# A change to a kernel

A Trainium2 kernel in raw Bass. Each change is traced through the code before it is run; then its result is given, and at the end why.

## The inputs

From the reference program:

~~~python
D_MODEL = 2048
BATCH = 1
SEQ = 256
DEPTH = 1
CTX_LEN = 256
GRID_W = 64
GLA_HEADS = 4
GLA_V_WIDTH = D_MODEL // 2
GLA_K_WIDTH = GLA_V_WIDTH // 2
GLA_HEAD_K = GLA_K_WIDTH // GLA_HEADS
GLA_HEAD_V = GLA_V_WIDTH // GLA_HEADS
GLA_GATE_RANK = 16
GLA_GATE_TEMP = 16.0
GLA_CHUNK = 64
HY_WIDTH = D_MODEL // 2
HY_EMB_DIM = 33
HY_FILTER_HIDDEN = 64
HY_N_INNER = 2
HY_FAST_DECAY = 0.3
HY_SLOW_DECAY = 1.5
HY_DECAY_TARGET = 1e-2
FFN_HIDDEN = ((8 * D_MODEL // 3 + 255) // 256) * 256
NORM_EPS = 1e-6
IN_SIZES = (GLA_K_WIDTH, GLA_K_WIDTH, GLA_V_WIDTH, GLA_GATE_RANK, GLA_GATE_RANK,
            GLA_V_WIDTH, 3 * HY_WIDTH, 2 * D_MODEL)
IN_WIDTH = sum(IN_SIZES)
IN_OFFSETS = tuple(sum(IN_SIZES[:i + 1]) for i in range(len(IN_SIZES) - 1))
CTX_COL_START = IN_SIZES[0]
CTX_COL_END = sum(IN_SIZES[:5])
kernel_name = "hybrid_gla_hyena_dit_layer"
~~~

The reference program's inputs, by name, type and shape:

~~~text
x: float32 [1, 256, 2048]
c: float32 [1, 2048]
ctx: float32 [1, 256, 2048]
c_ctx: float32 [2048]
w_ada: float32 [1, 2048, 12288]
b_ada: float32 [1, 12288]
norm_pre_mix: float32 [1, 2048]
norm_post_mix: float32 [1, 2048]
norm_pre_ffn: float32 [1, 2048]
norm_post_ffn: float32 [1, 2048]
w_in: float32 [1, 2048, 10272]
gla_wg_f: float32 [1, 16, 512]
gla_bg_f: float32 [1, 512]
gla_wg_b: float32 [1, 16, 512]
gla_bg_b: float32 [1, 512]
gla_norm: float32 [1, 256]
hy_short_w: float32 [1, 3, 3072]
hy_short_b: float32 [1, 3072]
hy_emb_w: float32 [1, 33, 64]
hy_emb_b: float32 [1, 64]
hy_mlp_w: float32 [1, 2, 64, 64]
hy_mlp_b: float32 [1, 2, 64]
hy_freq: float32 [1, 3, 64]
hy_out_w: float32 [1, 64, 2048]
hy_skip: float32 [1, 1024]
p_gla: float32 [1, 1024, 2048]
p_hy: float32 [1, 1024, 2048]
w_out: float32 [1, 2048, 2048]
ffn_gate: float32 [1, 2048, 5632]
ffn_up: float32 [1, 2048, 5632]
ffn_down: float32 [1, 5632, 2048]
~~~

## The kernel

This version passes the check below. Parts that the changes do not touch are left out, as marked.

~~~python
import math
from contextlib import ExitStack
import numpy as np
import concourse.bass as bass
from concourse import mybir
D, SEQ, CTX = 2048, 256, 256
HEADS, DK, DV, RANK = 4, 128, 256, 16
KW_, VW_ = HEADS * DK, HEADS * DV
CHUNK, TEMP = 64, 16.0
HY, EMB, HID = 1024, 33, 64
FFN = 5632
EPS = 1e-6
P = 128
KD = D // P
C_Q, C_K, C_V, C_LR = 0, KW_, 2 * KW_, 2 * KW_ + VW_
C_G = C_LR + 2 * RANK
C_ZH = C_G + VW_
C_MG = C_ZH + 3 * HY
K_ID, K_ONE, K_TRI, K_TRC, K_REL, K_FWD = 0, 128, 256, 640, 896, 1408
K_SEL = K_FWD + 1024
K_END = K_SEL + 32
def layer(nc, x, c, ctxt, c_ctx, w_ada, b_ada, n_pre_mix, n_post_mix, n_pre_ffn, n_post_ffn, w_in,
# ... lines 23 to 27 left out
    MUL, ADD, SUB = ALU.mult, ALU.add, ALU.subtract
    es = ExitStack()
    with es:
        def sem(name):
            return es.enter_context(nc.semaphore(name))
        KB = 1024
        O_RAW, O_HI, O_A2, O_ACC, O_GB = 0, 32 * KB, 48 * KB, 56 * KB, 64 * KB
        O_HX, O_RC, O_M, O_C = 72 * KB, 104 * KB, 136 * KB, 192 * KB
        O_COL = O_C + K_END * 4
# ... lines 37 to 42 left out
        def at(name, off, shape, dt=f32):
            return nc.alloc_sbuf_tensor_at(name, shape, dt, offset=BASE + off)
# ... lines 45 to 49 left out
        acc = at("acc", O_ACC, [P, D])
        grow = at("grow", O_GB, [P, D])
# ... lines 52 to 55 left out
        win = at("win", O_HX + 8 * KB, [P, 2, HY])
        filt_e = at("filt_e", O_HX + 16 * KB, [P, 2, HY])
        filt_o = at("filt_o", O_HX + 24 * KB, [P, 2, HY])
        filt_f = at("filt_f", O_RC + 8 * KB, [P, HY])
# ... lines 60 to 66 stand in the diff
        hdn = at("hdn", O_C + K_TRI * 4 + 2048, [HID, 2, 256])
        junk = at("junk", O_GB, [P, D])
        hdt = at("hdt", O_RAW + 20 * KB, [HID, 4, 256])
        ztile = at("ztile", O_RAW + 24 * KB, [EMB, 256])
        embw = at("embw", O_RAW + 25 * KB, [EMB, HID])
        mlpw = at("mlpw", O_RAW + 25 * KB + 256, [HID, 2, HID])
# ... lines 73 to 111 left out
        pa = at("pa", O_M + 38 * KB, [P, 2, SEQ])
# ... lines 113 to 119 left out
        hf = at("hf", O_M, [P, FFN // P, SEQ])
        ft = at("ft", O_M + 44 * KB, [P, 4, 512])
# ... lines 122 to 124 left out
        cp = at("cp", O_C, [P, K_END])
        col1 = at("col1", O_COL, [P, P])
        col2 = at("col2", O_COL + 512, [P, 112])
        modc = at("modc", O_COL + 960, [P, 6, KD])
# ... lines 129 to 134 left out
        ones = cp[:, K_ONE:K_ONE + P]
# ... lines 136 to 141 left out
        B_SH1, B_SC1, B_SH2, B_SC2, N_MIX, N_FFN = 32, 48, 64, 80, 96, 112
        G_NORM, SH_W, SH_B, SKIP, L_B, L_F = 0, 2, 74, 98, 106, 109
        ps = es.enter_context(nc.psum_tensor("ps", [P, 4096], f32))
        def bank(b, n=1):
            return ps[:, 512 * b:512 * (b + n)]
# ... lines 147 to 153 stand in the diff
        s_rms, s_norm = sem("s_rms"), sem("s_norm")
        s_lrw, s_tri = sem("s_lrw"), sem("s_tri")
        s_win = sem("s_win")
        ada_in = [sem(f"ada_in{i}") for i in range(3)]
        ada_mm, ada_rows = sem("ada_mm"), sem("ada_rows")
        ada_cols, ada_mod = sem("ada_cols"), sem("ada_mod")
        turned, evt_done, hx_done = sem("turned"), sem("evt_done"), sem("hx_done")
        flt_pe, flt_dve = sem("flt_pe"), sem("flt_dve")
        spec_pe, spec_act = sem("spec_pe"), sem("spec_act")
        kv_pe, kv_ev = sem("kv_pe"), sem("kv_ev")
        s_id, s_vec1 = sem("s_id"), sem("s_vec1")
        t_sem = {e: sem(f"start_{e}") for e in "pda"}
        w_in_s = [sem(f"w_in{i}") for i in range(RING)]
        hi_done, lo_done, mm_done = sem("hi_done"), sem("lo_done"), sem("mm_done")
        ev_act, ev_dve, gate_done = sem("ev_act"), sem("ev_dve"), sem("gate_done")
        x_sem = {e: sem(f"step_{e}") for e in "pda"}
        a2_in = [sem(f"a2_in{i}") for i in range(2)]
        a2_done = sem("a2_done")
        s_wgz, s_kks, s_kkl, s_inv = sem("s_wgz"), sem("s_kks"), sem("s_kkl"), sem("s_inv")
# ... lines 173 to 182 stand in the diff
        y_sq, y_row, y_sum = sem("y_sq"), sem("y_row"), sem("y_sum")
        s_out = sem("s_out")
        c_act, c_dve, c_pe = sem("c_act"), sem("c_dve"), sem("c_pe")
        NKV = 24
        GROUPS = ([("q", i, 4) for i in range(2)] + [("g", i, 4) for i in range(4)]
# ... lines 188 to 190 left out
        UNITS = [(None, "kv", u % 3, u // 3, False) for u in range(NKV)]
        UNITS += [(n, kind, i, q, q == cnt - 1) for n, (kind, i, cnt) in enumerate(GROUPS)
                  for q in range(cnt)]
        NM = len(UNITS)
        NG = FFN // 256
# ... lines 196 to 210 left out
        STEPS = [("lrsum", 0, 25, "apd"), ("decay", 1, 30, "pad"), ("ctxw", 0, 32, "pad"),
                 ("ctxs", 0, 34, "pa"), ("decay", 0, 37, "pad"), ("kstate", 0, 39, "pad"),
                 ("kturn", 0, 41, "pad")]
        for h in range(HEADS):
# ... lines 215 to 226 stand in the diff
        def steps_at(u):
            return [n for n, s in enumerate(STEPS) if s[2] == u]
        def upto(table, engine, n):
            return sum(engine in s[-1] for s in table[:n + 1])
        def enter_step(eng, me, table, sems, n):
            order = table[n][-1]
            k = order.index(me)
            for e in (order[:k] if k else "pda"):
# ... lines 235 to 254 stand in the diff
        block = es.enter_context(nc.Block())
# ... lines 256 to 268 left out
        def _(sp):
# ... lines 270 to 276 stand in the diff
                             ).then_inc(s_vec1, 16)
# ... lines 278 to 281 left out
            def ada_load(n):
                if n >= 3:
                    sp.wait_ge(ada_mm, n - 2)
                for c_ in range(2):
                    sp.dma_start(ada_raw[n % 3][:, :, 256 * c_:256 * (c_ + 1)],
                                 ada[:, 4 * (n % 4):4 * (n % 4) + 4, c_,
# ... lines 288 to 303 stand in the diff
                for g_ in range(3):
                    weight_load(3 * b + 3 + g_)
# ... lines 306 to 328 left out
            for t in range(2):
                for hh in range(2):
                    sp.wait_ge(e_dve, 1 + 2 * t + hh)
                    sp.dma_start(out[P * t:P * (t + 1), 1024 * hh:1024 * (hh + 1)],
                                 yo[:, t, 1024 * hh:1024 * (hh + 1)]).then_inc(s_out, 16)
            sp.wait_ge(s_out, 64)
        @block.gpsimd
# ... lines 336 to 341 stand in the diff
            pool.dma_start(cp[:, K_TRI:K_FWD], k_pack[:, K_TRI:K_FWD]).then_inc(s_tri, 16)
# ... lines 343 to 347 left out
            def a2_load(a):
                if a >= 2:
                    pool.wait_ge(a2_done, a - 1)
                r = a % 32
                c0 = D * A2_CHUNK[a // 32] + 1024 * (r % 2)
# ... lines 353 to 381 stand in the diff
        def _(act):
            mine = [0]
            def link(ins):
                mine[0] += 1
                ins.then_inc(c_act, 1)
                act.wait_ge(c_act, mine[0])
            act.wait_ge(s_zero, 1)
            for v, r0, nr in ((gla_norm, G_NORM, 2), (sh_w, SH_W, 72), (sh_b, SH_B, 24),
                              (skip, SKIP, 8)):
                act.dma_start(vrow2[r0:r0 + nr, :], v.rearrange("a (r n) -> (a r) n", n=P)
# ... lines 392 to 401 stand in the diff
                if name == "turn":
                    act.wait_ge(s_zero, 3)
                    nc.scalar.activation(cs, col1[:, 0:2 * KD].rearrange("p (a k) -> p a k", a=2),
                                         ACT.Silu).then_inc(done, 1)
                else:
                    nc.scalar.activation(hdn[:, i % 2, :], hdt[:, 3, :], ACT.Sin).then_inc(done, 1)
            def square(t):
                act.wait_ge(s_ctx if t >= 2 else s_x, 16)
                link(nc.scalar.activation(junk[:], toks[:, t, :], ACT.Square,
                                          accum_out=st[:, t:t + 1]))
            def cut_high(uu):
                act.wait_ge(w_in_s[uu % RING], 16 * (uu // RING + 1))
                if uu >= 4:
                    unit_done(act, uu - 4)
                nc.scalar.activation(hi[:, uu % 4, :], raw[:, uu % RING, :], ACT.Copy
                                     ).then_inc(hi_done, 1)
# ... lines 418 to 422 left out
            def modulate(k):
                act.wait_ge(turned, k + 1)
                act.wait_ge(ada_mod, k // 2 + 1)
                for s_ in range(2):
                    ins = nc.scalar.activation(
                        toks[:, 2 * s_:2 * s_ + 2, P * k:P * (k + 1)],
                        bank(4 + k % 2)[:, 256 * s_:256 * (s_ + 1)].rearrange("p (t n) -> p t n", t=2),
                        ACT.Identity, bias=modc[:, 2 + s_, k:k + 1], scale=modc[:, s_, k:k + 1])
                ins.then_inc(evt_done, 1)
            def spectrum(m):
                act.wait_ge(spec_pe, m + 1)
                i, k, half = m // 4, m // 2 % 2, m % 2
# ... lines 435 to 477 stand in the diff
                b = banks_of(n)
# ... lines 479 to 563 left out
            nc.scalar.activation(st[:, 24:26], st[:, 22:24], ACT.Sqrt, bias=eps[:, 0:1],
                                 scale=1.0 / D).then_inc(j_act, 1)
            for uu in (NM + 2, NM + 3):
# ... lines 567 to 572 stand in the diff
                                     bias=modc[:, 5, j:j + 1], scale=modc[:, 4, j:j + 1]
# ... lines 574 to 633 left out
        def _(dve):
            mine = [0]
            V = nc.vector
            def link(ins):
                mine[0] += 1
                ins.then_inc(c_dve, 1)
                dve.wait_ge(c_dve, mine[0])
# ... lines 641 to 643 left out
            def start_step(name, i=0):
# ... lines 645 to 658 left out
                elif name == "sine":
# ... lines 660 to 668 left out
                    link(V.scalar_tensor_tensor(hdt[:, 0, :], hdt[:, 1, :], -TWO_PI[1],
                                                hdt[:, 2, :], MUL, ADD))
                    link(V.scalar_tensor_tensor(hdt[:, 2, :], hdt[:, 1, :], -TWO_PI[2],
# ... lines 672 to 694 stand in the diff
                    ins = V.tensor_scalar(toks[:, t, cols], toks[:, t, cols], st[:, 8 + t:9 + t],
                                          None, MUL)
                ins.then_inc(s_norm, 1)
            def columns(b):
                dve.wait_ge(ada_cols, b + 1)
                m = bank(6)[:, 0:8].rearrange("p (h k v) -> p h v k", h=2, v=2)
                kt_ = slice(2 * b, 2 * b + 2)
                V.tensor_tensor(modc[:, 2:4, kt_], m[:, 0], modb[:, 0, :, kt_], ADD)
                link(V.tensor_tensor(modc[:, 0:2, kt_], m[:, 1], modb[:, 1, :, kt_], ADD))
                V.tensor_tensor(modc[:, 0:2, kt_], modc[:, 0:2, kt_], modb[:, 2, :, kt_], MUL
# ... lines 705 to 710 stand in the diff
                high, low = (hxc[:, :, k, c0:c0 + 256].rearrange("p s (t n) -> p s t n", t=2)
                             for c0 in (0, 256))
                link(V.tensor_copy(high, src))
                V.tensor_tensor(low, src, high.bitcast(f32), SUB).then_inc(hx_done, 1)
            def kv_evac(b, idx):
                p = 12 * b + idx
                g_, s_, t = idx // 4, idx // 2 % 2, idx % 2
# ... lines 718 to 725 stand in the diff
                dst = part
                if b == NB - 1:
# ... lines 728 to 733 left out
            def unit_low(uu):
                dve.wait_ge(hi_done, uu + 1)
                cut_low(uu)
            start_step("turn", 0)
            start_step("turn", 1)
            for i in range(3):
                start_step("sine", i)
# ... lines 741 to 771 stand in the diff
                dve.wait_ge(ev_act, n + 1)
# ... lines 773 to 823 left out
            def a2(a):
                r = a % 32
                dve.wait_ge(a2_in[a % 2], 16 * (a // 2 + 1))
                src, dst = a2raw[:, a % 2, :], acc[:, 1024 * (r % 2):1024 * (r % 2 + 1)]
# ... lines 828 to 837 stand in the diff
                    V.scalar_tensor_tensor(dst, src, cs[:, 0, r // 2:r // 2 + 1], dst, MUL, ADD
                                           ).then_inc(a2_done, 1)
            def step(n):
                name, i, _, order = STEPS[n]
                enter_step(dve, "d", STEPS, x_sem, n)
                done = x_sem["d"]
                if name == "lrsum":
                    V.memset(lr[32:33, :], 1.0)
                    V.tensor_copy(lr[0:32, :], bank(0)[0:32, :]).then_inc(done, 1)
# ... lines 847 to 857 stand in the diff
                elif name == "row":
                    dve.wait_ge(s_row[1], 16)
                    V.tensor_tensor(grow[:], grow[:], acc[:], MUL).then_inc(done, 1)
# ... lines 861 to 966 left out
            dve.wait_ge(j_dve, 4)
# ... lines 968 to 976 stand in the diff
                cols = slice(1024 * k, 1024 * (k + 1))
# ... lines 978 to 983 stand in the diff
                    dve.wait_ge(hi_done, NM + j // 4 + 1)
                    cut_low(NM + j // 4)
                dve.wait_ge(n_act, j + 1)
                if j == 0:
                    dve.wait_ge(mm_done, NM)
# ... lines 989 to 1022 stand in the diff
                    hf[:, bass.ds(it * 4 + kt_i, 1), :].rearrange("p a n -> p (a n)")
# ... lines 1024 to 1040 left out
            def finish_tile(t):
# ... lines 1042 to 1048 left out
                dve.wait_ge(y_row, 2 * t + 2)
                for half in range(2):
# ... lines 1051 to 1056 stand in the diff
            scaled_row(0, 1)
            finish_tile(0)
# ... lines 1059 to 1062 left out
        def _(pe):
            mm, turn = nc.tensor.matmul, nc.tensor.transpose
            def start_step(name, i=0):
                enter_step(pe, "p", START, t_sem, startno(name, i))
# ... lines 1067 to 1096 stand in the diff
                for t in range(2):
                    ins = mm(bank(7), fwd[:, t, 256 * k + P * i:256 * k + P * (i + 1)],
                             src[:, t, 512 * half:512 * (half + 1)], start=(t == 0), stop=(t == 1))
                ins.then_inc(spec_pe, 1)
            def ada_unit(n):
                pe.wait_ge(ada_in[n % 3], 32 * (n // 3 + 1))
                if n >= 4 and n % 4 == 0:
                    pe.wait_ge(ada_mod, n // 4)
                for q in range(4):
                    ins = mm(bank(6)[32 * q:32 * q + 32, :], csp[:, 4 * (n % 4) + q, :],
                             ada_raw[n % 3][:, q, :], start=(n % 4 == 0), stop=(n % 4 == 3),
                             tile_position=(0, 32 * q))
                ins.then_inc(ada_mm, 1)
            def columns(b):
                pe.wait_ge(ada_rows, b + 1)
                for r in range(4):
                    ins = mm(bank(6)[:, 2 * r:2 * r + 2], modrow[:, P * r:P * (r + 1)], sel[:, 0:2],
                             start=True, stop=True)
                ins.then_inc(ada_cols, 1)
# ... lines 1116 to 1144 left out
            def kv_piece(b, idx):
# ... lines 1146 to 1157 stand in the diff
                n, kind, i, q, _ = UNITS[uu]
                b = banks_of(n)
                if q == 0:
                    if n >= 2:
                        pe.wait_ge(ev_dve, n - 1)
                        pe.wait_ge(ev_act, n - 1)
# ... lines 1164 to 1170 stand in the diff
                        k = 4 * q + kq
# ... lines 1172 to 1189 left out
            def step(n):
                name, i, _, order = STEPS[n]
                enter_step(pe, "p", STEPS, x_sem, n)
                done = x_sem["p"]
                if name == "lrsum":
                    pe.wait_ge(kv_ev, 12 * NB)
# ... lines 1196 to 1205 stand in the diff
                                     stop=True)
# ... lines 1207 to 1301 left out
                elif name == "idft":
                    pe.wait_ge(s_inv, 16)
                    for k in range(4):
                        ch = 4 * i + k
                        for m in range(4):
                            ins = mm(ps[:, 256 * k:256 * (k + 1)],
# ... lines 1308 to 1325 stand in the diff
            columns(0)
            for b in range(NB):
# ... lines 1328 to 1331 left out
                for idx in range(12):
                    kv_piece(b, idx)
                    for what in AFTER[b].get(idx, ""):
                        if what == "a":
                            ada_unit(nth_unit(b, idx))
                        elif what == "t":
                            turn_tokens(2 * b + 2)
# ... lines 1339 to 1363 stand in the diff
                        pe.wait_ge(n_dve, 4 * q + kq + 1)
                    for t in range(2):
                        ins = tile_products(4 * k + 2 * up + t, NM + j, 256 * kq + P * t, hx2,
                                            4 * q + kq, q == kq == 0, 4 * q + kq == KD - 1)
                ins.then_inc(mm_done, 1)
# ... lines 1369 to 1382 left out
            for j in range(2, 8):
                ffn_unit(j)
# ... lines 1385 to 1393 stand in the diff
                    pe.wait_ge(hs_lo, (kt_i + 1) if it is None else it * 4 + (kt_i + 1))
                    for half in range(2):
                        uu = NM + NF + 2 * kt_i + half
                        pe.wait_ge(lo_done, (uu + 1) if it is None else it * 8 + (uu + 1))
                        for t in range(2):
                            for s in range(2):
                                ins = token_products(4 * t + 2 * half + s, hs, t, kt_i % 4,
# ... lines 1401 to 1407 stand in the diff
            down(range(FFN // P - 4, FFN // P - 2))
# ... lines 1409 to 1456 left out
    win = np.exp(-tt * deltas[None, :]).astype(f)
# ... lines 1458 to 1489 left out
~~~

## The check

Each version is built for the chip and then run in the instruction-level simulator with its race detector on. The run must end, and the outputs must be finite and agree with the reference within bounds. A version can fail by a data race, a semaphore race, a deadlock, NaN or inf, wrong values, a read of memory that it has not written, or a refusal by the build. The simulator fills memory that was never written with NaN and refuses most reads of bytes that still belong to an earlier tile.

## Change 1, to the kernel above

~~~diff
--- before.py
+++ after.py
@@ -60,7 +60,7 @@
         filt_b = at("filt_b", O_RC + 12 * KB, [P, HY])
         kk = at("kk", O_RC + 16 * KB, [P, 2, 2, HY])
         toks = at("toks", O_M + 16 * KB, [P, 4, D])
-        outw = at("outw", O_A2, [HID, D])
+        outw = at("outw", O_RC + 24 * KB, [HID, D])
         modrow = at("modrow", O_EVC, [P, 512])
         lrq = at("lrq", O_EVC, [P, 512])
         lrw = at("lrw", O_C + K_TRI * 4, [P, KD, 32])
@@ -147,7 +147,7 @@
         def halves(b, part):
             return bank(b, 2).rearrange("p (t h n) -> p t h n", t=2, h=2)[:, :, part, :]
         kk_dram = nc.dram_tensor("kk_dram", [P, 4 * HY], f32, kind="Internal").ap()
-        s_const = sem("s_const")
+        s_emb, s_fwd = sem("s_emb"), sem("s_fwd")
         s_vec = sem("s_vec")
         s_zero = sem("s_zero")
         s_x, s_ctx = sem("s_x"), sem("s_ctx")
@@ -173,10 +173,11 @@
         s_row = [sem(f"s_row{i}") for i in range(4)]
         s_x1 = sem("s_x1")
         j_act, j_dve, j_pe = sem("j_act"), sem("j_dve"), sem("j_pe")
+        j_cols, j_mod = sem("j_cols"), sem("j_mod")
         j_sum, j_xn, w_sq = sem("j_sum"), sem("j_xn"), sem("w_sq")
         n_pe, n_act, n_dve = sem("n_pe"), sem("n_act"), sem("n_dve")
         f_act, f_add, f_up = sem("f_act"), sem("f_add"), sem("f_up")
-        f_silu, f_dve = sem("f_silu"), sem("f_dve")
+        f_silu, f_dve, s_grow = sem("f_silu"), sem("f_dve"), sem("s_grow")
         hs_hi, hs_lo = sem("hs_hi"), sem("hs_lo")
         e_act, e_dve = sem("e_act"), sem("e_dve")
         y_done = sem("y_done")
@@ -215,12 +216,11 @@
             STEPS += [("cum", h, 43 + 8 * h, "pad"), ("score", h, 46 + 8 * h, "pd"),
                       ("mix", h, 49 + 8 * h, "pa")]
         STEPS += [("sumsq", 0, 76, "pda"), ("onorm", 0, 78, "d"), ("onorm", 1, 80, "d"),
-                  ("onorm", 2, 82, "d"), ("onorm", 3, 84, "d"), ("uturn", 0, 87, "pa"),
-                  ("red", 0, 89, "pd")]
-        STEPS += [("dft", i, 93 + 5 * i, "pd") for i in range(4)]
-        STEPS += [("red", 1, 110, "pd"), ("idft", 0, 114, "pd"), ("idft", 1, 118, "pd"),
-                  ("cut", 0, 124, "d"), ("cut", 1, 130, "d"), ("red", 2, 150, "pd"),
-                  ("row", 0, 154, "d")]
+                  ("onorm", 2, 82, "d"), ("onorm", 3, 84, "d"), ("uturn", 0, 87, "pa")]
+        STEPS += [("dft", i, 93 + 5 * i, "pd") for i in range(3)]
+        STEPS += [("red", 0, 106, "pd"), ("dft", 3, 108, "pd"), ("idft", 0, 114, "pd"),
+                  ("idft", 1, 118, "pd"), ("cut", 0, 124, "d"), ("cut", 1, 130, "d"),
+                  ("red", 1, 152, "pd"), ("row", 0, 158, "d")]
         PLACE = {(0, 0): 0, (0, 2): 1, (1, 1): 2, (1, 2): 3, (0, 1): 4, (1, 0): 5}
         def stepno(name, i=0):
             return next(n for n, s in enumerate(STEPS) if s[:2] == (name, i))
@@ -235,20 +235,21 @@
                 v = upto(table, e, n if k else n - 1)
                 if v and (k or e != me):
                     eng.wait_ge(sems[e], v)
-        A2_CHUNK = [3, 4, 2, 5]
-        A2_AT = ([27 + int(1.8 * a) for a in range(32)] + [92 + int(0.5 * a) for a in range(32)]
-                 + [112 + int(1.1 * a) for a in range(32)] + [158 + int(1.95 * a) for a in range(32)])
+        A2_CHUNK = [3, 2, 4, 5]
+        A2_AT = ([27 + int(2.45 * a) for a in range(32)] + [110 + int(1.25 * a) for a in range(32)]
+                 + [162 + int(1.6 * a) for a in range(32)])
         def a2_at(u):
             return [a for a, v in enumerate(A2_AT) if v == u]
         START = [("turn", 0, "pda"), ("turn", 1, "pd")]
-        START += [("sine", i, "pda") for i in range(3)] + [("filt", 0, "pd")]
+        START += [("sine", i, "pda") for i in range(3)]
         def startno(name, i=0):
             return next(n for n, s in enumerate(START) if s[:2] == (name, i))
         NB = 8
-        AFTER = [{2: "a", 4: "a", 3: "t", 7: "a", 9: "a", 10: "c"} for _ in range(2)]
+        AFTER = [{1: "a", 3: "at", 5: "a", 8: "a", 9: "c"}, {0: "a", 1: "at", 3: "a", 6: "a", 8: "c"}]
         AFTER += [{0: "a", 1: "at", 2: "a", 5: "a", 7: "c"} for _ in range(NB - 3)] + [{}]
-        SPEC_AFTER = {1: {0: 0, 3: 1, 5: 2, 8: 3}, 2: {0: 4, 3: 5, 6: 6, 8: 7}}
-        FILT_AFTER = {0: {0: 0, 2: 1, 4: 2, 6: 3}}
+        MOD_AT = [9, 8] + [7] * (NB - 3)
+        FILT_AFTER = [{1: 0, 4: 1, 7: 2, 10: 3}, {0: 4, 2: 5, 4: 6, 6: 7}] + [{}] * (NB - 2)
+        SPEC_AFTER = {0: 0, 1: 1, 2: 2, 3: 3, 4: 4, 6: 5, 8: 6, 10: 7}
         LR_BEFORE = {3: 0, 4: 1, 5: 2, 7: 3}
         def nth_unit(b, idx):
             return 4 * (b + 1) + sum(AFTER[b].get(i, "").count("a") for i in range(idx))
@@ -270,7 +271,8 @@
             for v, r0, nr in ((c, 0, 16), (c_ctx, 16, 16)):
                 sp.dma_start(vrow1[r0:r0 + nr, :], v.rearrange("a (r n) -> (a r) n", n=P)
                              ).then_inc(s_vec1, 16)
-            sp.dma_start(cp[:, K_ID:K_ONE + P], k_pack[:, K_ID:K_ONE + P]).then_inc(s_id, 16)
+            for c0, c1 in ((K_ID, K_ONE + P), (K_SEL, K_END)):
+                sp.dma_start(cp[:, c0:c1], k_pack[:, c0:c1]).then_inc(s_id, 16)
             for v, r0, nr in ((b_ada[:, 0:2 * D], 32, 32), (b_ada[:, 3 * D:5 * D], 64, 32),
                               (n_pre_mix, 96, 16), (n_pre_ffn, 112, 16)):
                 sp.dma_start(vrow1[r0:r0 + nr, :], v.rearrange("a (r n) -> (a r) n", n=P)
@@ -288,16 +290,18 @@
                                      256 * (n // 4):256 * (n // 4 + 1)]).then_inc(ada_in[n % 3], 16)
             def weight_load(uu):
                 if uu == 5:
-                    sp.wait_ge(t_sem["p"], upto(START, "p", startno("filt")))
+                    sp.wait_ge(t_sem["a"], upto(START, "a", startno("sine", 2)))
                 if uu >= RING:
                     unit_done(sp, uu - RING)
                 srcw, kt_n = unit_source(uu)
                 dst = raw[:, uu % RING, :].rearrange("p (k n) -> p k n", k=kt_n)
                 sp.dma_start(dst, srcw).then_inc(w_in_s[uu % RING], 16)
-            for n in range(4):
+            for n in range(3):
                 ada_load(n)
-            for uu in range(3):
-                weight_load(uu)
+            weight_load(0)
+            ada_load(3)
+            weight_load(1)
+            weight_load(2)
             for b in range(NB - 1):
                 for n in range(3):
                     ada_load(4 * b + 4 + n)
@@ -336,6 +340,7 @@
         def _(pool):
             pool.dma_start(outw[:], out_w).then_inc(s_win, 16)
             pool.dma_start(win[:], k_win.rearrange("(t p) n -> p t n", p=P)).then_inc(s_win, 16)
+            pool.dma_start(cp[:, K_FWD:K_SEL], k_pack[:, K_FWD:K_SEL]).then_inc(s_fwd, 16)
             pool.wait_ge(spec_act, 8)
             pool.dma_start(kk_dram, kk[:].rearrange("p a b n -> p (a b n)")).then_inc(s_kks, 16)
             pool.wait_ge(kv_pe, 12 * (NB - 1) + 1)
@@ -353,29 +358,31 @@
                 pool.dma_start(a2raw[:, a % 2, :], ada[:, r // 2, c0:c0 + 1024]
                                ).then_inc(a2_in[a % 2], 16)
             pool.wait_ge(kv_ev, 12 * NB)
-            for a in range(32):
+            for a in range(25):
                 a2_load(a)
             for e in "pda":
                 pool.wait_ge(x_sem[e], upto(STEPS, e, stepno("onorm", 3)))
             pool.wait_ge(s_kks, 16)
             pool.dma_start(kk2[:].rearrange("p a b n -> p (a b n)"), kk_dram).then_inc(s_kkl, 16)
             pool.dma_start(inv[:], k_inv.rearrange("k p n -> p k n")).then_inc(s_inv, 16)
-            for a in range(32, 64):
+            for a in range(25, 34):
                 a2_load(a)
             pool.wait_ge(x_sem["d"], upto(STEPS, "d", stepno("dft", 3)))
             pool.dma_start(grow[:], b_ada[:, 2 * D:3 * D].broadcast_to([P, D])).then_inc(s_row[0], 16)
-            for a in range(64, 96):
+            for a in range(34, 64):
                 a2_load(a)
-            pool.wait_ge(x_sem["p"], upto(STEPS, "p", stepno("red", 2)))
+            pool.wait_ge(x_sem["p"], upto(STEPS, "p", stepno("red", 1)))
             pool.dma_start(acc[:], n_post_mix.broadcast_to([P, D])).then_inc(s_row[1], 16)
-            for a in range(96, 116):
+            for a in range(64, 87):
                 a2_load(a)
             pool.wait_ge(ev_dve, N_GRP["w"][0])
             pool.dma_start(x1[:], x.rearrange("(t p) n -> p t n", p=P)).then_inc(s_x1, 16)
-            for a in range(116, 128):
+            for a in range(87, 96):
                 a2_load(a)
             pool.wait_ge(j_dve, 4)
             pool.dma_start(grow[:], b_ada[:, 5 * D:6 * D].broadcast_to([P, D])).then_inc(s_row[2], 16)
+            for a in range(96, 128):
+                a2_load(a)
             pool.wait_ge(j_pe, 1)
             pool.dma_start(acc[:], n_post_ffn.broadcast_to([P, D])).then_inc(s_row[3], 16)
         @block.scalar
@@ -392,10 +399,9 @@
                               ).then_inc(s_vec, 16)
             for v, r0, nr in ((emb_b, L_B, 1), (mlp_b, L_B + 1, 2), (freq, L_F, 3)):
                 act.dma_start(vrow2[r0:r0 + nr, 0:HID], v).then_inc(s_vec, 16)
-            act.dma_start(ztile[:], k_zt).then_inc(s_const, 16)
-            act.dma_start(embw[:], emb_w).then_inc(s_const, 16)
-            act.dma_start(mlpw[:], mlp_w.rearrange("i p n -> p i n")).then_inc(s_const, 16)
-            act.dma_start(cp[:, K_FWD:], k_pack[:, K_FWD:]).then_inc(s_const, 16)
+            act.dma_start(ztile[:], k_zt).then_inc(s_emb, 16)
+            act.dma_start(embw[:], emb_w).then_inc(s_emb, 16)
+            act.dma_start(mlpw[:], mlp_w.rearrange("i p n -> p i n")).then_inc(s_emb, 16)
             def start_step(name, i=0):
                 enter_step(act, "a", START, t_sem, startno(name, i))
                 done = t_sem["a"]
@@ -435,43 +441,42 @@
                 nc.scalar.activation(kk[:, i, k, 512 * half:512 * (half + 1)], bank(7), ACT.Copy
                                      ).then_inc(spec_act, 1)
             start_step("turn")
+            square(0)
+            square(1)
             start_step("sine", 0)
-            square(0)
-            start_step("sine", 1)
-            square(1)
-            start_step("sine", 2)
             square(2)
             square(3)
+            start_step("sine", 1)
             nc.scalar.activation(st[:, 4:8], st[:, 0:4], ACT.Sqrt, bias=eps[:, 0:1],
                                  scale=1.0 / D).then_inc(s_rms, 1)
+            start_step("sine", 2)
+            cut_high(0)
             rows(0)
             modulate(0)
             modulate(1)
-            for uu in range(3):
-                cut_high(uu)
+            cut_high(1)
+            cut_high(2)
             for b in range(NB):
                 cut_high(3 * b + 3)
-                if b in SPEC_AFTER:
-                    spectrum(4 * b - 4)
+                if b == 2:
+                    for m in range(3):
+                        spectrum(m)
                 cut_high(3 * b + 4)
-                if b in SPEC_AFTER:
-                    spectrum(4 * b - 3)
-                if b == 1:
-                    spectrum(2)
-                if b < 2 or b == NB - 1:
+                if b in (0, NB - 1):
                     cut_high(3 * b + 5)
-                if b == 1:
+                if b == 2:
                     spectrum(3)
+                    spectrum(4)
                 if b < NB - 1:
                     rows(b + 1)
+                    if b == 2:
+                        spectrum(5)
+                    modulate(2 * b + 2)
+                    modulate(2 * b + 3)
+                if 0 < b < NB - 1:
+                    cut_high(3 * b + 5)
                 if b == 2:
                     spectrum(6)
-                if b < NB - 1:
-                    modulate(2 * b + 2)
-                    modulate(2 * b + 3)
-                if 2 <= b < NB - 1:
-                    cut_high(3 * b + 5)
-                if b == 2:
                     spectrum(7)
             def evac(n):
                 kind, i, cnt = GROUPS[n]
@@ -567,6 +572,8 @@
                 first_high(uu)
             for j in range(KD):
                 act.wait_ge(n_pe, j + 1)
+                if j == 0:
+                    act.wait_ge(j_mod, 1)
                 if j >= 2:
                     act.wait_ge(n_dve, j - 1)
                 nc.scalar.activation(evt2[:, j % 2, :], bank(4 + j % 4)[:, 0:256], ACT.Identity,
@@ -672,23 +679,20 @@
                                                 hdt[:, 0, :], MUL, ADD))
                     V.tensor_scalar(hdt[:, 3, :], hdt[:, 2, :], 3.1415925, -3.1415925,
                                     ALU.min, ALU.max).then_inc(done, 1)
-                elif name == "filt":
+            def filter_part(m):
+                i, cols = m // 4, slice(512 * (m // 2 % 2), 512 * (m // 2 % 2 + 1))
+                if m == 0:
                     dve.wait_ge(s_win, 32)
-                    V.tensor_tensor(filt_f[:], bank(0, 2), win[:, 0, :], MUL)
-                    link(V.tensor_tensor(filt_b[:], bank(2, 2), win[:, 0, :], MUL))
-                    link(V.memset(filt_b[0:1, :], 0.0))
-                    V.tensor_tensor(filt_e[:, 0, :], filt_f[:], filt_b[:], ADD)
-                    V.tensor_tensor(filt_o[:, 0, :], filt_f[:], filt_b[:], SUB).then_inc(done, 1)
-            def filter_part(m):
-                cols = slice(512 * (m // 2), 512 * (m // 2 + 1))
                 dve.wait_ge(flt_pe, m + 1)
-                ins = V.tensor_tensor((filt_f, filt_b)[m % 2][:, cols], bank(7), win[:, 1, cols], MUL)
+                ins = V.tensor_tensor((filt_f, filt_b)[m % 2][:, cols], bank(7), win[:, i, cols], MUL)
                 if m % 2 == 0:
                     ins.then_inc(flt_dve, 1)
                     return
                 link(ins)
-                V.tensor_tensor(filt_e[:, 1, cols], filt_f[:, cols], filt_b[:, cols], ADD)
-                V.tensor_tensor(filt_o[:, 1, cols], filt_f[:, cols], filt_b[:, cols], SUB
+                if m == 1 or m == 3:
+                    link(V.memset(filt_b[0:1, cols], 0.0))
+                V.tensor_tensor(filt_e[:, i, cols], filt_f[:, cols], filt_b[:, cols], ADD)
+                V.tensor_tensor(filt_o[:, i, cols], filt_f[:, cols], filt_b[:, cols], SUB
                                 ).then_inc(flt_dve, 1)
             def normalize(cols):
                 for t in range(4):
@@ -705,6 +709,8 @@
                                 ).then_inc(ada_mod, 1)
             def features(k):
                 dve.wait_ge(evt_done, k + 1)
+                if k == 4:
+                    dve.wait_ge(flt_dve, 8)
                 if k == 8:
                     dve.wait_ge(s_kks, 16)
                 src = toks[:, :, P * k:P * (k + 1)].rearrange("p (s t) n -> p s t n", s=2)
@@ -718,8 +724,6 @@
                 part = kvp[:, 11 - idx, :]
                 dve.wait_ge(kv_pe, p + 1)
                 if b == 0:
-                    if idx == 8:
-                        dve.wait_ge(flt_pe, 4)
                     V.tensor_copy(part, bank(idx % 4)).then_inc(kv_ev, 1)
                     return
                 dve.wait_ge(kv_ev, p - 11)
@@ -741,31 +745,29 @@
             dve.wait_ge(s_rms, 1)
             link(V.reciprocal(st[:, 8:12], st[:, 4:8]))
             normalize(slice(0, 256))
+            unit_low(0)
             normalize(slice(256, D))
-            start_step("filt")
             columns(0)
             features(0)
             features(1)
-            unit_low(0)
             unit_low(1)
             for b in range(NB):
                 for idx in range(12):
                     kv_evac(b, idx)
-                    if b in FILT_AFTER and idx in FILT_AFTER[b]:
+                    if idx in FILT_AFTER[b]:
                         filter_part(FILT_AFTER[b][idx])
                     if b == 0 and idx == 1:
                         unit_low(2)
                     if b == NB - 1 and idx == 1:
                         dve.wait_ge(kv_ev, 12 * b + 2)
                         V.memset(wgz[:], 0.0).then_inc(s_zero, 1)
-                    if idx in (1, 5, 9) and b or idx in (3, 6, 9) and not b:
-                        unit_low(3 * b + 3 + (idx - 1) // 4 if b else 2 + idx // 3)
-                    if "c" in AFTER[b].get(idx, ""):
-                        columns(b + 1)
-                    if b < NB - 1 and (idx in (8, 9) if b >= 2 else idx == 11):
-                        features(2 * b + 2 + (idx == 9))
-                        if b < 2:
-                            features(2 * b + 3)
+                    if idx in ((3, 6, 8) if b == 0 else (1, 5, 10)):
+                        unit_low(3 * b + 3 + idx // 4)
+                    if b < NB - 1:
+                        if idx == MOD_AT[b]:
+                            columns(b + 1)
+                        if idx in (MOD_AT[b] + 1, MOD_AT[b] + 2):
+                            features(2 * b + 1 + idx - MOD_AT[b])
             def evac(n):
                 kind, i, cnt = GROUPS[n]
                 b = banks_of(n)
@@ -828,10 +830,12 @@
                 if r < 2:
                     if a == 0:
                         dve.wait_ge(kv_ev, 12 * NB)
-                    elif 32 <= a < 96:
-                        dve.wait_ge(x_sem["p"], upto(STEPS, "p", stepno("red", a // 32 - 1)))
-                    elif a >= 96:
+                    elif a < 64:
+                        dve.wait_ge(x_sem["p"], upto(STEPS, "p", stepno("red", 0)))
+                    elif a < 96:
                         dve.wait_ge(x_sem["d"], upto(STEPS, "d", stepno("row")))
+                    else:
+                        dve.wait_ge(j_cols, 1)
                     V.tensor_scalar(dst, src, cs[:, 0, 0:1], None, MUL).then_inc(a2_done, 1)
                 else:
                     dve.wait_ge(a2_done, a - 1)
@@ -847,11 +851,6 @@
                 elif name == "red" and i == 0:
                     V.tensor_tensor(modc[:, 5, :], bank(0)[:, 0:KD], col1[:, B_SH2:B_SH2 + KD], ADD
                                     ).then_inc(done, 1)
-                elif name == "red" and i == 1:
-                    link(V.tensor_tensor(modc[:, 4, :], bank(0)[:, 0:KD], col1[:, B_SC2:B_SC2 + KD],
-                                         ADD))
-                    V.scalar_tensor_tensor(modc[:, 4, :], modc[:, 4, :], 1.0,
-                                           col1[:, N_FFN:N_FFN + KD], ADD, MUL).then_inc(done, 1)
                 elif name == "red":
                     dve.wait_ge(s_row[0], 16)
                     V.tensor_tensor(grow[:], bank(0, 4), grow[:], ADD).then_inc(done, 1)
@@ -968,9 +967,10 @@
             for t in range(2):
                 V.scalar_tensor_tensor(x1[:, t, :], yt[:, t, :], st[:, 20 + t:21 + t],
                                        x1[:, t, :], MUL, ADD).then_inc(j_dve, 1)
-            dve.wait_ge(j_pe, 1)
-            dve.wait_ge(s_row[2], 16)
-            V.tensor_tensor(grow[:], bank(0, 4), grow[:], ADD).then_inc(f_up, 2)
+            dve.wait_ge(j_cols, 1)
+            link(V.tensor_tensor(modc[:, 4, :], bank(0)[:, 0:KD], col1[:, B_SC2:B_SC2 + KD], ADD))
+            V.scalar_tensor_tensor(modc[:, 4, :], modc[:, 4, :], 1.0, col1[:, N_FFN:N_FFN + KD], ADD,
+                                   MUL).then_inc(j_mod, 1)
             dve.wait_ge(j_act, 4)
             link(V.reciprocal(st[:, 26:28], st[:, 24:26]))
             for k in range(2):
@@ -978,6 +978,8 @@
                 for t in range(2):
                     ins = V.tensor_scalar(xn[:, t, cols], x1[:, t, cols], st[:, 26 + t:27 + t],
                                           None, MUL)
+                    if t == k == 0:
+                        ins.then_inc(f_dve, 1)
                 ins.then_inc(j_xn, 1)
             for j in range(KD):
                 if j % 4 == 2:
@@ -989,34 +991,43 @@
                 link(V.tensor_copy(hx2[:, j, 0:256], evt2[:, j % 2, :]))
                 V.tensor_tensor(hx2[:, j, 256:512], evt2[:, j % 2, :],
                                 hx2[:, j, 0:256].bitcast(f32), SUB).then_inc(n_dve, 1)
-            dve.wait_ge(s_row[3], 16)
-            dve.wait_ge(f_up, 2)
-            V.tensor_tensor(grow[:], grow[:], acc[:], MUL).then_inc(f_dve, 1)
             def low_at(uu, it=None, per=16):
                 dve.wait_ge(hi_done, (uu + 1) if it is None else it * per + (uu + 1))
                 cut_low(uu)
-            with dve.Fori(0, NG // 2) as it:
+            def gate_up(it, j):
+                low_at(NM + j, it)
+                if j in (10, 18):
+                    k = (j - 10) // 8
+                    dve.wait_ge(f_act, it * 2 + (k + 1))
+                    V.tensor_tensor(ft[:, 2].rearrange("p (t n) -> p t n", t=2), halves(4 * k, 0),
+                                    ft[:, 0].rearrange("p (t n) -> p t n", t=2), ADD
+                                    ).then_inc(f_add, 1)
+                    V.tensor_tensor(ft[:, 3].rearrange("p (t n) -> p t n", t=2),
+                                    halves(4 * k + 2, 0),
+                                    ft[:, 1].rearrange("p (t n) -> p t n", t=2), ADD
+                                    ).then_inc(f_up, 1)
+                if j in (11, 19):
+                    k = (j - 11) // 8
+                    dve.wait_ge(f_silu, it * 2 + (k + 1))
+                    dve.wait_ge(f_up, it * 2 + (k + 1))
+                    V.tensor_tensor(hf[:, bass.ds(it * 4 + 2 * k, 2), :],
+                                    ft[:, 2].rearrange("p (t n) -> p t n", t=2),
+                                    ft[:, 3].rearrange("p (t n) -> p t n", t=2), MUL
+                                    ).then_inc(f_dve, 1)
+            for it in range(8):
                 for j in range(4, 20):
-                    low_at(NM + j, it)
-                    if j in (10, 18):
-                        k = (j - 10) // 8
-                        dve.wait_ge(f_act, it * 2 + (k + 1))
-                        V.tensor_tensor(ft[:, 2].rearrange("p (t n) -> p t n", t=2),
-                                        halves(4 * k, 0),
-                                        ft[:, 0].rearrange("p (t n) -> p t n", t=2), ADD
-                                        ).then_inc(f_add, 1)
-                        V.tensor_tensor(ft[:, 3].rearrange("p (t n) -> p t n", t=2),
-                                        halves(4 * k + 2, 0),
-                                        ft[:, 1].rearrange("p (t n) -> p t n", t=2), ADD
-                                        ).then_inc(f_up, 1)
-                    if j in (11, 19):
-                        k = (j - 11) // 8
-                        dve.wait_ge(f_silu, it * 2 + (k + 1))
-                        dve.wait_ge(f_up, it * 2 + (k + 3))
-                        V.tensor_tensor(hf[:, bass.ds(it * 4 + 2 * k, 2), :],
-                                        ft[:, 2].rearrange("p (t n) -> p t n", t=2),
-                                        ft[:, 3].rearrange("p (t n) -> p t n", t=2), MUL
-                                        ).then_inc(f_dve, 1)
+                    gate_up(it, j)
+                    if j % 4 == 1:
+                        a2(96 + 4 * it + j // 4 - 1)
+            with dve.Fori(8, NG // 2 - 1) as it:
+                for j in range(4, 20):
+                    gate_up(it, j)
+            for j in range(4, 20):
+                gate_up(NG // 2 - 1, j)
+                if j == 14:
+                    dve.wait_ge(j_pe, 1)
+                    dve.wait_ge(s_row[2], 16)
+                    V.tensor_tensor(grow[:], bank(0, 4), grow[:], ADD).then_inc(s_grow, 1)
             def hidden_low(kt_i, slot, it=None):
                 dve.wait_ge(hs_hi, (kt_i + 1) if it is None else it * 4 + (kt_i + 1))
                 src = hf[:, kt_i, :] if it is None else \
@@ -1051,6 +1062,9 @@
                     cols = slice(1024 * half, 1024 * (half + 1))
                     V.scalar_tensor_tensor(yo[:, t, cols], yo[:, t, cols], st[:, 12 + t:13 + t],
                                            x1[:, t, cols], MUL, ADD).then_inc(e_dve, 1)
+            dve.wait_ge(s_row[3], 16)
+            dve.wait_ge(s_grow, 1)
+            link(V.tensor_tensor(grow[:], grow[:], acc[:], MUL))
             dve.wait_ge(y_done, 1)
             scaled_row(0, 0)
             dve.wait_ge(y_sq, 1)
@@ -1067,30 +1081,29 @@
                 done = t_sem["p"]
                 if name == "turn" and i == 0:
                     pe.wait_ge(s_vec1, 16 * 6)
-                    pe.wait_ge(s_id, 16)
+                    pe.wait_ge(s_id, 32)
                     turn(bank(4)[:, 0:P], vrow1[:], ident).then_inc(done, 1)
                 elif name == "turn":
                     pe.wait_ge(s_vec, 16 * 7)
-                    pe.wait_ge(s_const, 16 * 4)
                     turn(bank(5)[:, 0:112], vrow2[:], ident[0:112, 0:112]).then_inc(done, 1)
                 elif name == "sine":
+                    pe.wait_ge(s_emb, 48)
                     w, v = (embw[:], ztile[:]) if i == 0 else (mlpw[:, i - 1, :], hdn[:, (i - 1) % 2, :])
                     mm(ps[0:HID, 2048:2304], w, v, start=True, stop=True).then_inc(done, 1)
-                elif name == "filt":
+            def filter_part(m):
+                if m == 0:
                     pe.wait_ge(s_win, 32)
-                    for k in range(4):
-                        ins = mm(bank(k), hdn[:, 0, 0:P], outw[:, 512 * k:512 * (k + 1)], start=True,
-                                 stop=True)
-                    ins.then_inc(done, 1)
-            def filter_part(m):
-                if m:
+                    pe.wait_ge(t_sem["a"], upto(START, "a", startno("sine", 2)))
+                else:
                     pe.wait_ge(flt_dve, m)
-                c0 = HY * (m % 2) + 512 * (m // 2)
-                mm(bank(7), hdn[:, 0, P:2 * P], outw[:, c0:c0 + 512], start=True, stop=True
+                i, c0 = m // 4, HY * (m % 2) + 512 * (m // 2 % 2)
+                mm(bank(7), hdn[:, 0, P * i:P * (i + 1)], outw[:, c0:c0 + 512], start=True, stop=True
                    ).then_inc(flt_pe, 1)
             def spectrum(m):
-                pe.wait_ge(flt_dve, 4)
-                if m:
+                if m == 0:
+                    pe.wait_ge(s_fwd, 16)
+                    pe.wait_ge(flt_dve, 8)
+                else:
                     pe.wait_ge(spec_act, m)
                 i, k, half = m // 4, m // 2 % 2, m % 2
                 src = (filt_e, filt_o)[k]
@@ -1146,12 +1159,14 @@
                 p, uu = 12 * b + idx, 3 * b + idx // 4
                 feat, t = (hx, hc)[idx // 2 % 2], idx % 2
                 if idx == 0:
-                    pe.wait_ge(hx_done, 2 * b + 2)
+                    pe.wait_ge(hx_done, 2 * b + 1)
                 if idx % 4 == 0:
                     pe.wait_ge(lo_done, uu + 1)
                 if p >= 4:
                     pe.wait_ge(kv_ev, p - 3)
                 for kq in range(2):
+                    if idx == 0 and kq:
+                        pe.wait_ge(hx_done, 2 * b + 2)
                     ins = token_products(idx % 4, feat, t, 2 * b + kq, uu, 512 * kq, kq == 0, kq == 1)
                 ins.then_inc(kv_pe, 1)
             def unit(uu):
@@ -1164,7 +1179,7 @@
                     if kind == "p" and i == 0:
                         for e in "pda":
                             if e != "p":
-                                pe.wait_ge(x_sem[e], upto(STEPS, e, len(STEPS) - 1))
+                                pe.wait_ge(x_sem[e], upto(STEPS, e, stepno("red", 1)))
                 pe.wait_ge(lo_done, uu + 1)
                 if kind in ("q", "g", "zh", "mg"):
                     for kq in range(4):
@@ -1196,10 +1211,8 @@
                     ins = mm(bank(0)[0:32, :], sel, lrq[:], start=True, stop=True)
                 elif name == "red":
                     pe.wait_ge(a2_done, 32 * (i + 1))
-                    if i < 2:
-                        for j in range(KD):
-                            ins = mm(bank(0)[:, j:j + 1], acc[:, P * j:P * (j + 1)], ones[:, 0:1],
-                                     start=True, stop=True)
+                    if i == 0:
+                        ins = column_sums()
                     else:
                         for q in range(4):
                             ins = mm(bank(q), ones, acc[:, 512 * q:512 * (q + 1)], start=True,
@@ -1308,18 +1321,24 @@
                                      kk2[:, m % 2, m // 2, P * ch:P * (ch + 1)], inv[:, m, :],
                                      start=(m == 0), stop=(m == 3))
                 ins.then_inc(done, 1)
+            def column_sums():
+                for j in range(KD):
+                    ins = mm(bank(0)[:, j:j + 1], acc[:, P * j:P * (j + 1)], ones[:, 0:1],
+                             start=True, stop=True)
+                return ins
             def head_squares():
                 for e in range(2):
                     ins = mm(bank(3)[:, 0:SEQ], ones, o2[:, e, :], start=(e == 0), stop=(e == 1))
                 return ins
             start_step("turn", 0)
             start_step("turn", 1)
-            for i in range(3):
-                start_step("sine", i)
-            start_step("filt")
+            start_step("sine", 0)
+            start_step("sine", 1)
             pe.wait_ge(t_sem["a"], 1)
-            for n in range(3):
-                ada_unit(n)
+            ada_unit(0)
+            start_step("sine", 2)
+            ada_unit(1)
+            ada_unit(2)
             turn_tokens(0)
             turn_tokens(1)
             ada_unit(3)
@@ -1339,25 +1358,23 @@
                             turn_tokens(2 * b + 3)
                         else:
                             columns(b + 1)
-                    if b in FILT_AFTER and idx in FILT_AFTER[b]:
+                    if idx in FILT_AFTER[b]:
                         filter_part(FILT_AFTER[b][idx])
-                    if b in SPEC_AFTER and idx in SPEC_AFTER[b]:
-                        spectrum(SPEC_AFTER[b][idx])
+                    if b == 2 and idx in SPEC_AFTER:
+                        spectrum(SPEC_AFTER[idx])
             for uu in range(NKV, NM):
                 unit(uu)
                 for n in steps_at(uu):
                     if "p" in STEPS[n][3]:
                         step(n)
-            pe.wait_ge(a2_done, 128)
+            pe.wait_ge(a2_done, 96)
             pe.wait_ge(ev_act, N_GRP["w"][0] + 1)
             pe.wait_ge(j_dve, 2)
-            for q in range(4):
-                ins = mm(bank(q), ones, acc[:, 512 * q:512 * (q + 1)], start=True, stop=True)
-            ins.then_inc(j_pe, 1)
+            column_sums().then_inc(j_cols, 1)
             def ffn_unit(j, it=None):
                 k, up, q = j // 8, j // 4 % 2, j % 4
-                if j % 8 == 0:
-                    pe.wait_ge(f_up, k + 1 if it is None else it * 2 + (k + 3))
+                if j % 8 == 0 and it is not None:
+                    pe.wait_ge(f_up, it * 2 + (k + 1))
                 pe.wait_ge(lo_done, NM + j + 1 if it is None else it * 16 + (NM + 16 + j + 1))
                 for kq in range(4):
                     if it is None and j < 4:
@@ -1385,9 +1402,17 @@
             pe.wait_ge(n_act, KD)
             for j in range(8, 16):
                 ffn_unit(j)
-            with pe.Fori(0, NG // 2 - 1) as it:
+            with pe.Fori(0, NG // 2 - 2) as it:
                 for j in range(16):
                     ffn_unit(j, it)
+            for j in range(16):
+                ffn_unit(j, NG // 2 - 2)
+                if j == 11:
+                    pe.wait_ge(a2_done, 128)
+                    pe.wait_ge(f_up, NG - 1)
+                    for q in range(4):
+                        ins = mm(bank(q), ones, acc[:, 512 * q:512 * (q + 1)], start=True, stop=True)
+                    ins.then_inc(j_pe, 1)
             def down(kts, it=None):
                 for kt_i in kts:
                     off = 0 if it is None else it
@@ -1401,7 +1426,8 @@
                                                      uu, 512 * s, kt_i == 0,
                                                      kt_i == FFN // P - 1)
                         ins.then_inc(mm_done, 1)
-            pe.wait_ge(f_up, NG + 2)
+            pe.wait_ge(f_up, NG)
+            pe.wait_ge(s_grow, 1)
             down(range(4))
             with pe.Fori(0, FFN // P // 4 - 2) as it:
                 down(range(4, 8), it)
~~~

### Trace

1. Hunks in order.
- `outw` moves from `O_A2` to `O_RC + 24 KB`.
- `s_const` splits into `s_emb` and `s_fwd`; `s_id` counts two DMAs. `j_cols`, `j_mod`, `s_grow` are new.
- STEPS loses one `red`; `A2_CHUNK` is reordered; `A2_AT` has 96 entries.
- START loses `filt`; filters become eight `filter_part` calls in bank 7.
- SP, Pool and ACT orders change, and `features(4)` waits on `flt_dve`.
- The last modulation chunk (a2 96..127) moves into the FFN loop. `f_up` loses its initial 2, `f_dve` gets its first count elsewhere, and loops are peeled.

2. `outw` is 2048*4 = 8 KB at 128..136 KB. `kk` is 16 KB from `O_RC + 16 KB`, so `outw` lies on `kk[:, 1]`. Could ACT write `kk[:, 1]` (spectrum 4..7) while PE still reads `outw`? Spectrum 0 on PE has `pe.wait_ge(flt_dve, 8)`, every `flt_dve` follows a `flt_pe`, and ACT waits `spec_pe`. All eight reads precede. The old `kv_evac` wait on `flt_pe` at idx 8 protected the old place, where nothing of `outw` now lies.

3. `hxc` gives each k 2 KB and each s 32 KB, by its slices and the `win`/`kk` guards; that layout is inferred. Then k = 4 starts at `O_HX + 8 KB`, which is `win`, and at `O_RC + 8 KB`, which is `filt_f`. Filter parts 4..7 run at b=1, idx 0, 2, 4, 6; `features(4)` runs at idx 9 behind `flt_dve >= 8`. `filt_e` and `kk` start at k = 8, where `s_kks` is awaited. Closed.

4. Filter counts: part m increments `flt_dve` once, and PE part m waits `flt_dve >= m`, so bank 7 alternates strictly. m=0,1 fill columns 0..511 for i=0; m=2,3 fill 512..1023; m=4..7 repeat for i=1. The memset of row 0 happens at m=1 and m=3 only, i=0, matching the old step. `link` orders the product before it and the memset before ADD and SUB. `filt_f` from the even part is ordered through `flt_dve` to PE and back through `flt_pe`. `hdn[:, 0, 128*i:...]` waits ACT's sine 2.

5. Removing `filt` removes PE's wait for DVE after sine 2 in bank 4 (`ps[.., 2048:2304]`). Does `turn_tokens(0)`, which lands in `bank(4)`, overwrite it too early? Its body is left out. It reads normalized `toks`, which DVE signals on `s_norm` after its sine steps and their links; that is the wait expected in the left-out lines.

6. Constants: `K_SEL:K_END` comes by SP, `s_id >= 32` on PE before the first turn; `K_FWD:K_SEL` by Pool, `s_fwd` before spectrum 0; `ztile`, `embw`, `mlpw` by three DMAs, `s_emb >= 48`. Each wait takes the full total, as the Trainium skill demands for DMA completion (16 per DMA). `weight_load(5)` overwrites `hdt` after ACT's sine 2, its last reader.

7. Startup deadlock? SP now blocks on `ada_load(3)`, which needs `ada_mm >= 1`, before weights 1 and 2. PE reaches `ada_unit(0)` after sine 1, and sine needs no weight. ACT: squares, sines, `cut_high(0)` (weight 0 is issued before `ada_load(3)`), `rows(0)`. DVE's `unit_low(0)` needs only that cut. It moves.

8. kv trips. b=0 on DVE: unit_low(2) at idx 1; 3, 4, 5 at idx 3, 6, 8 (3 + idx//4); columns(1) at 9; features 2, 3 at 10, 11. ACT does cuts 3, 4, 5 (needing `kv_pe` 4 and 8), then `rows(1)`; PE's `columns` is at idx 9 after the unit at 8. b=1: columns at 8, features 4 and 5 at 9 and 10, with unit_low(8) at 10 before features(5); ACT's cut 8 follows modulate 5, which needs `ada_mod` 3 from idx 8. b=2: spectra at PE idx 0,1,2,3,4,6,8,10. ACT takes 0..2, cut 10 (`kv_pe` 28, idx 3), 3, 4, rows(3) (last unit at idx 5), 5, modulates, cut 11, 6, 7. PE at idx 8 needs `spec_act` 6, given before the modulates. b=7 has no modulate. No cycle.

9. Feature wait: `kv_piece` idx 0 now waits `2*b + 1`, then `2*b + 2` before kq=1 reads k = 2b+1. Correct split.

10. A2. Chunk 0 ends at unit 27+75=102; `red 0` at 106 needs `a2_done` 32. a2(32) at 110 waits PE's red 0. Chunk 1 ends at 148, red 1 at 152 needs 64; `A2_CHUNK[1]=2` is the gate added into `grow`. Row at 158; a2(64) at 162 waits row. Chunk 2 ends at 210. Pool: loads 0..24 stop before the onorm wait (a2(24) at 85, onorm 3 at 84); loads up to 33 need `a2_done` 32; a2(34) at 112 follows dft 3 at 108. Load 87 sits behind `ev_dve`, and a2(87) runs at 198, later than the old load 116's use at 197. No cycle.

11. Scale column: PE waits `a2_done >= 96`, then `column_sums` in bank 0; DVE waits `j_cols`, writes `modc[:, 4]`, increments `j_mod`; ACT waits `j_mod` at j=0. a2(96) waits `j_cols` before overwriting `acc`. `ffn_unit(0)` no longer waits `f_up`; does it hit bank 0 under DVE's read? Its first product waits `n_dve >= 1`, incremented by DVE after `j_mod`. `ffn_unit(8)` follows `n_act >= KD`.

12. FFN counts, NG=22. DVE trips: 0..7 unrolled, 8..9 in Fori, then 10. PE: first trip, Fori 0..8, then 9: eleven. PE's it=0, k=0 waits `f_up >= 1`, DVE trip 0's first evacuation. a2 indices: j=5,9,13,17 give 96+4*it+0..3, ending at 127. `f_dve` totals 1+22 as before, so left-out ACT waits keep their counts.

13. Gate sums: after j=11 of the last trip PE waits `a2_done` 128 and `f_up` 21, so banks 0..3 are drained. DVE increments 21 at j=10, before its j=11 low. DVE waits `j_pe` after j=14; PE's j=12..15 write banks 6 and 7. `down` waits `f_up` 22 and `s_grow`. Pool refills `acc` after `j_pe`; DVE multiplies after `s_row[3]`. Closed.

14. Remaining uncertainty: `a2raw`, `acc` and `cs` now live through the FFN loop, and squares 0 and 1 write `junk` before sine 0. The aliases that could matter are in left-out lines; the printed `hf`, `ft` and `hi` do not reach `O_A2` or `O_ACC`.

15. No printed line yields a fault. The riskiest new access is the gate matmul into banks 0..3 inside the last FFN trip, closed by `pe.wait_ge(f_up, NG - 1)` and, afterwards, `pe.wait_ge(s_grow, 1)`. The forecast is a pass, with a data race through an unseen alias as the main alternative.

Verdict before the run: it passes the check (chance of passing: 71 in 100).

### Result

The version deadlocked.

~~~text
DeadlockException: Deadlock detected!
simulate(): machine quiescent with 47 timeline(s) still parked — deadlock:
  core 0 I-1410: parked on SemWait { wait: SyncWait { sync_type: semaphore, id: 146, ant_name: Some("step_p"), wait_mode: sem_ge_imm, wait_value: Some(2), wait_reg: None }, receive_overhead_ns: 8 }
  core 0 I-3069: parked on SemWait { wait: SyncWait { sync_type: semaphore, id: 146, ant_name: Some("step_p"), wait_mode: sem_ge_imm, wait_value: Some(25), wait_reg: None }, receive_overhead_ns: 7 }
[cut]
~~~

## Trying a fix

The second message line parks a wait for `step_p` at 25. In STEPS, PE's 25th step is `red` 0: seven early, twelve over the heads, `sumsq`, `uturn`, three `dft`, then it. `a2(1)`, at unit 29, takes that wait: `r` is 1, `a == 0` fails, and the new `elif a < 64` catches it. The old `32 <= a < 96` let it pass. DVE stops there, so PE lacks the low halves of later units and never reaches `decay` 1 at unit 30, PE's second step, whose absence holds the first line's `step_p` wait for 2, likely ACT's. A repair must keep chunk 0 clear of `red` 0. Narrowing only the `elif` would drop `a2(1)` into the `row` wait, so the first branch must take the whole chunk. The later ranges are right.

~~~diff
--- before.py
+++ after.py
@@ -829,5 +829,5 @@
                 src, dst = a2raw[:, a % 2, :], acc[:, 1024 * (r % 2):1024 * (r % 2 + 1)]
                 if r < 2:
-                    if a == 0:
+                    if a < 32:
                         dve.wait_ge(kv_ev, 12 * NB)
                     elif a < 64:
~~~

`a2(0)` and `a2(1)` now wait for `kv_ev` at 96, already reached there, and 32 and 33 still wait for `red` 0, so no wait points ahead. The patch adds no count and no space. What remains is anything the early stop hid: `red` 0 between two `dft` steps, the third chunk's additions inside the peeled FFN trips, and aliases of `acc` or `a2raw` in left-out lines. The printed counts close, so a pass is more likely than not. Chance of passing: 76 in 100.

The patched version passed the check.

The run confirms the cure (the patched version was not run on a chip). `a2(1)` repeats the wait that `a2(0)` has passed on DVE, so no overlap is given up. "The first branch must take the whole chunk" is too strong: lower bounds on every later branch would also do. "Never reaches `decay` 1" rests on left-out loop lines. The forecast's "third chunk" in the FFN trips is the fourth: indices 96 to 127.

## Why change 1 failed

The rule that decides the case comes from the code: a wait must not need work queued behind it on the same engine. PE's `red` 0 asks for `pe.wait_ge(a2_done, 32 * (i + 1))`, and `a2(1)` to `a2(31)` stand behind DVE's own wait. Before the change, the lower bound in `elif 32 <= a < 96:` kept a=1 out. On a chip (not run) the waits are unsatisfiable in any timing as well, a usual cause of hangs by the Trainium skill on debugging hangs.

The trace in hindsight. Step 10 went wrong. It named the wait of a2(32) on `red` 0 and never ran a=1 through the new chain, although the enclosing `if r < 2:` lets it in. Setting a=1 against PE's `pe.wait_ge(a2_done, 32 * (i + 1))` would have shown the cycle before the run. Its closing "No cycle" is false, and so is step 15's "No printed line yields a fault".

One number is also wrong: the chunk that step 10 calls chunk 2 ends at 162 + int(1.6 * 31) = 211, not 210. That changes nothing here.

Step 14 turned the remaining doubt toward unseen aliases and away from the fault in the printed hunk. The patched version passed with those aliases untouched.

To carry over. When an index-range chain of waits is rewritten, run every index that enters the enclosing branch, the second one included, and check that nothing each wait needs, directly or through another engine, is queued behind it on the same engine.
